# A change to a kernel

A Trainium2 kernel in raw Bass. Each change is traced through the code before it is run; then its result is given, and at the end why.

## The inputs

From the reference program:

~~~python
D_MODEL = 2048
BATCH = 1
SEQ = 256
DEPTH = 2
N_MIXERS = 2
HEAD_DIM = 128
N_QK_HEADS = D_MODEL // HEAD_DIM
N_V_HEADS = 2 * N_QK_HEADS
QK_DIM = N_QK_HEADS * HEAD_DIM
V_DIM = N_V_HEADS * HEAD_DIM
GDN_CONV_DIM = 2 * QK_DIM + V_DIM
GDN_PROJ_DIM = GDN_CONV_DIM + V_DIM + 4 * N_V_HEADS
SHORT_CONV_WIDTH = 5
CHUNK = 64
CONF_WIDTH = 31
FFN_HIDDEN = (8 * D_MODEL + 3 * 256 - 1) // (3 * 256) * 256
N_GDN_LAYERS = (DEPTH + 1) // 2
N_CONF_LAYERS = DEPTH // 2
RMS_EPS = 1e-6
LN_EPS = 1e-5
L2_EPS = 1e-6
kernel_name = "hybrid_gdn_conformer_encoder"
_drawn_inputs = setup_inputs
def setup_inputs(seed: int = 0) -> dict:
    key = jax.random.key(seed)
    ks = iter(jax.random.split(key, 32))
    f32 = jnp.float32
    nrm = lambda shape, s: jax.random.normal(next(ks), shape, f32) * s
    D = D_MODEL
    dt = jnp.exp(jax.random.uniform(next(ks), (N_GDN_LAYERS, 2, N_V_HEADS), f32,
                                    float(np.log(1e-3)), float(np.log(1e-1))))
    return {
        "x": nrm((BATCH, SEQ, D), 1.0),
        "c": nrm((BATCH, D), 1.0),
        "ada_w": nrm((DEPTH, D, 6 * D), 0.5 * D ** -0.5),
        "ada_b": nrm((DEPTH, 6 * D), 0.02),
        "norm_w": 1.0 + nrm((DEPTH, 4, D), 0.1),
        "gdn_in_w": nrm((N_GDN_LAYERS, D, GDN_PROJ_DIM), D ** -0.5),
        "gdn_conv_w": nrm((N_GDN_LAYERS, SHORT_CONV_WIDTH, GDN_CONV_DIM), SHORT_CONV_WIDTH ** -0.5),
        "gdn_A_log": jnp.log(jax.random.uniform(next(ks), (N_GDN_LAYERS, 2, N_V_HEADS), f32, 1.0, 16.0)),
        "gdn_dt_bias": dt + jnp.log(-jnp.expm1(-dt)),
        "gdn_norm_w": 1.0 + nrm((N_GDN_LAYERS, HEAD_DIM), 0.1),
        "gdn_out_w": nrm((N_GDN_LAYERS, V_DIM, D), V_DIM ** -0.5),
        "cf_pw1_w": nrm((N_CONF_LAYERS, D, 2 * D), D ** -0.5),
        "cf_pw1_b": nrm((N_CONF_LAYERS, 2 * D), 0.02),
        "cf_dw_w": nrm((N_CONF_LAYERS, CONF_WIDTH, D), CONF_WIDTH ** -0.5),
        "cf_dw_b": nrm((N_CONF_LAYERS, D), 0.02),
        "cf_ln_w": 1.0 + nrm((N_CONF_LAYERS, D), 0.1),
        "cf_ln_b": nrm((N_CONF_LAYERS, D), 0.02),
        "cf_pw2_w": nrm((N_CONF_LAYERS, D, D), D ** -0.5),
        "cf_pw2_b": nrm((N_CONF_LAYERS, D), 0.02),
        "ffn_in_w": nrm((DEPTH, D, 2 * FFN_HIDDEN), D ** -0.5),
        "ffn_out_w": nrm((DEPTH, FFN_HIDDEN, D), FFN_HIDDEN ** -0.5),
    }
def setup_inputs(seed=0):
    import zlib
    import numpy as np
    out = dict(_drawn_inputs(seed))
    spreads = {}
    factors = {'cf_pw1_b': 5.313, 'cf_dw_b': 3.037, 'cf_ln_b': 5.366, 'cf_pw2_b': 3.136}
    for name, (base, spread) in spreads.items():
        noise = np.random.default_rng([zlib.crc32(name.encode()), seed]).standard_normal(out[name].shape)
        drawn = base * np.exp(spread * noise) if base else spread * noise
        out[name] = __import__('jax').numpy.asarray(drawn.astype(out[name].dtype))
    for name, factor in factors.items():
        out[name] = (out[name] * factor).astype(out[name].dtype)
    return out
~~~

## The kernel

This version passes the check below. Parts that the changes do not touch are left out, as marked.

~~~python
import concourse.bass as bass
from concourse import mybir
from contextlib import ExitStack, contextmanager
P = 128
D = 2048
T = 256
TT = T // P
KC = D // P
NSL = 512
KT = 4
TILE = KT * NSL
HQ, HV = 16, 32
# ... lines 13 to 15 left out
NZ = VD // NSL
# ... lines 17 to 24 left out
class Tally:
    def __init__(self, sem, n=0):
        self.sem, self.n, self.off = sem, n, 0
    def inc(self, instruction):
        instruction.then_inc(self.sem, 1)
        self.n += 1
    def at(self):
        return self.n + self.off
    def wait(self, engine):
        engine.wait_ge(self.sem, self.at())
# ... lines 35 to 42 left out
def build(nc, x_in, c_in, ada_w, ada_b, norm_w, gdn_in_w, gdn_conv_w, gdn_A_log, gdn_dt_bias,
# ... lines 44 to 49 left out
    ds = bass.ds
    MUL, ADD, SUB, MIN = ALU.mult, ALU.add, ALU.subtract, ALU.min
    I32 = mybir.dt.int32
    G_QKV = 0
    G_Z = G_QKV + 4 * NQKV
    G_GO = G_Z + 4 * NZ
# ... lines 56 to 67 left out
    with stack:
        def sb(name, shape, dt=F32, at=stack):
            return at.enter_context(nc.sbuf_tensor(name, shape, dt))
        def sem(name):
            return stack.enter_context(nc.semaphore(name))
# ... lines 73 to 83 left out
        wraw = sb("wraw", [P, 4, TILE])
# ... lines 85 to 143 left out
        baT = ba[:, :, :].rearrange("p t c -> p (t c)")
        crow = kst[0:KC, 0, 0:P]
        sdec = x[:, :, :].rearrange("p t (c i j) -> p (t c) i j", c=2, i=32)
# ... lines 147 to 161 stand in the diff
        os = sb("os", [P, 4, P], at=p2a)
        osq = sb("osq", [P, 4, P], at=p2a)
# ... lines 164 to 174 stand in the diff
        o_lo = sb("o_lo", [P, HV, T], F32R, at=p2)
        yg = sb("yg", [P, TT, D], at=p2)
        dump0 = sb("dump0", [P, NSL], at=p2)
# ... lines 178 to 208 left out
        dwo = y[:, :, :].rearrange("p a (k t) -> p (a k) t", t=T)
        lnsq = aacc3[:, :, :].rearrange("p a (q n) -> p (a q) n", q=2)
# ... lines 211 to 217 stand in the diff
        ps_o = psn[:, 0:2, :].rearrange("p a (b m) -> p (a b) m", m=P)
        ps_oT = psn[:, 2:4, :]
        w_land = [sem(f"w_land{i}") for i in range(4)]
        w_hi = sem("w_hi")
        w_lo = sem("w_lo")
# ... lines 223 to 276 left out
        c_init = sem("c_init")
        c_v = sem("c_v")
        c_s = sem("c_s")
        c_p = sem("c_p")
        rows_out, rr_out = sem("rows_out"), sem("rr_out")
        s_land = sem("s_land")
        inv_out0, inv_out = sem("inv_out0"), sem("inv_out")
        qk_land, rr_land, v_land, z_land, inv_land = (sem(n) for n in ("qk_land", "rr_land", "v_land", "z_land", "inv_land"))
        kq_done = sem("kq_done")
        ex_done = sem("ex_done")
# ... lines 287 to 293 stand in the diff
        oc_ok = sem("oc_ok")
        x_done, r2_done = sem("x_done"), sem("r2_done")
# ... lines 296 to 304 left out
        pb_land = sem("pb_land")
        diag_ok, dwp_done, dwp_ok = sem("diag_ok"), sem("dwp_done"), sem("dwp_ok")
# ... lines 307 to 320 stand in the diff
                n, m = 31 - j, j + 1
                shape = [P, 4, n, m]
                tmp = stmp[:, :, 0:n * m].rearrange("p c (i k) -> p c i k", k=m)
                to = work[:, :, m:32, 0:m]
                count.wait(nc.vector)
                count.inc(nc.vector.tensor_tensor(tmp, sdec[:, :, m:32, j].unsqueeze(3).broadcast_to(shape),
                                                  work[:, :, j, 0:m].unsqueeze(2).broadcast_to(shape), MUL))
                count.wait(nc.vector)
                count.inc(nc.vector.tensor_tensor(to, to, tmp, ADD))
        def rows4(w, r0, n0):
            return w[ds(r0, KT * P), ds(n0, NSL)].rearrange("(j p) n -> p j n", p=P)
# ... lines 332 to 334 left out
        GO_ADA, at = {}, 0
# ... lines 336 to 343 left out
        def _(sp):
            def load_w(g, slot, src, dst=None, unsplit=0, raw=False):
                if raw:
                    sp.wait_ge(w_used, g - 3)
                elif not isinstance(g, int) or g >= 4:
                    sp.wait_ge(w_lo, g - 3 - unsplit)
                sp.dma_start(tile4(wraw[:, slot, :]) if dst is None else dst, src).then_inc(w_land[slot], 16)
            def load_ada(a, ring, flat, k):
                layer, part = flat
                slot = load_ada.slot
# ... lines 354 to 356 left out
                sp.dma_start(ring[:, slot, :], ada_w[layer][ds(k * P, P), ds(part * D, D)]).then_inc(a_land[slot], 16)
# ... lines 358 to 407 left out
            inv_view = d_inv.rearrange("(h t q) s i j -> h t q i s j", t=TT, q=4)
            def load_qk(h):
                sp.dma_start(qk[:, 0, :], d_qkn[ds(HQ + h, 1)].rearrange("a p t -> p (a t)")).then_inc(qk_land, 16)
                sp.dma_start(qk[:, 1, :], d_qkn[ds(h, 1)].rearrange("a p t -> p (a t)")).then_inc(qk_land, 16)
            def load_rr(h, to=rr):
                sp.dma_start(to[:, :, :].rearrange('p c t -> p (c t)'), d_rr[ds(h, 1)].rearrange("a c t -> (a c t)").partition_broadcast(P)).then_inc(rr_land, 16)
            def load_v(h):
                sp.dma_start(vt[:, :, :, :].rearrange("p t a m -> p t (a m)"),
                             d_v[:, :, ds(2 * P * h, 2 * P)].rearrange("t p n -> p t n")).then_inc(v_land, 16)
            def load_z(h):
# ... lines 418 to 427 stand in the diff
                if s + 2 < HQ:
                    sp.wait_ge(ex_done, s + 2)
                    load_rr(s + 2)
# ... lines 431 to 444 stand in the diff
                if s == 1:
                    sp.wait_ge(z_out, 16 * NZ)
                if s >= 2:
                    sp.wait_ge(og_done, s - 1)
                if 1 <= s <= HQ:
                    load_z(s - 1)
            def store_inv():
                sp.wait_ge(c_v, C_INV)
                for part, to in ((slice(0, 16), inv_out0), (slice(16, P), inv_out)):
                    for (s0, s1), src in (((2, 6), sinv[:, :]), ((6, 8), sdec[:, 0:2]), ((0, 2), sdec[:, 2:4])):
                        sp.dma_start(d_inv[part, s0:s1].rearrange("p s i j -> p (s i j)"),
                                     src[part].rearrange("p s i j -> p (s i j)")).then_inc(to, 16)
# ... lines 457 to 468 left out
            load_w(G_GO, G_GO % 4, rows4(gdn_out, 0, 0))
            sp.wait_ge(c_init, C_CONST + 1)
            sp.wait_ge(inv_out0, 48)
            load_inv(0)
            sp.wait_ge(kq_done, 1)
# ... lines 474 to 479 stand in the diff
                    sp.wait_ge(inv_out, 48)
                    sp.dma_start(x[:, :, :], x_in[0].rearrange("(t p) d -> p t d", p=P)).then_inc(x_land, 16)
            def load_ada2(m):
                load_ada(64 + m, aring2, (0, 4), m)
            sp.wait_ge(w_used, G_GO + 1)
            go_raw(4)
            sp.wait_ge(w_used, G_GO + 2)
            go_raw(5)
            sp.wait_ge(o_done, HQ)
            go_raw(3)
            sp.wait_ge(w_used, G_GO + 3)
            go_raw(6)
            sp.wait_ge(w_used, G_GO + 6)
            go_raw(7)
            for n in range(1, 4):
                for j in range(8):
                    if n == 1 and j < 4:
                        sp.wait_ge(w_used, G_GO + (4, 5, 7, 8)[j])
                        sp.dma_start(tile4(wraw[:, (G_GO + j) % 4, :]), rows4(gdn_out, j * KT * P, NSL)).then_inc(w_land[(G_GO + j) % 4], 16)
                    else:
                        load_w(G_GO + 8 * n + j, (G_GO + j) % 4, rows4(gdn_out, j * KT * P, n * NSL), unsplit=8)
# ... lines 501 to 555 left out
        def _(pe):
            mm = nc.tensor.matmul
# ... lines 558 to 560 left out
            def tile32(g, slot, ps, a, kcs, first, last, ready):
                pe.wait_ge(w_land[slot], 4 * (g - slot) + 16)
# ... lines 563 to 568 left out
            def tile(g, slot, ps, a_hi, a_lo, kcs, first, last, width=NSL, ready=None):
# ... lines 570 to 578 left out
                pe.wait_ge(w_lo, g + 1 - unsplit[0])
# ... lines 580 to 685 left out
            def gate_sums():
                pe.wait_ge(c_init, C_TRI)
# ... lines 688 to 718 left out
            def z_slice(z, par, lag1=False, lag2=None, first=False):
                S = S_Z + z
                pe.wait_ge(ps_read, S - 1)
                for j in range(4):
# ... lines 723 to 725 left out
                    if first and j == 1:
                        pe.wait_ge(qk_land, 32)
                        pe.wait_ge(conv_done, NQKV)
                        for jt in range(2):
                            i = mm(pst[:, 2 * jt:2 * jt + 2, :], qk[:, 0, jt * P:(jt + 1) * P],
# ... lines 731 to 736 left out
            for z in range(2, NZ):
                z_slice(z, z % 2, first=z == NZ - 1)
# ... lines 739 to 741 left out
            def step(s):
                par, b, e = s % 2, s - 1, s - 3
                M, A, B, C = s + 1 < HQ, s < HQ, 0 <= b < HQ, 0 <= e < HQ
                q = 1 - par
# ... lines 746 to 765 stand in the diff
                        pe.wait_ge(oT_done, e)
                    for v in range(2):
# ... lines 768 to 770 left out
                if s == HQ:
                    go_tile(GO_ORDER[0])
                if s == HQ + 1:
                    go_tile(GO_ORDER[3])
                    go_tile(GO_ORDER[4])
                if B:
                    pe.wait_ge(uc0_done, b + 1)
                    for c in range(4):
# ... lines 779 to 797 stand in the diff
                    pe.wait_ge(aq_done, s + 1)
                    for jt in range(2):
                        i = mm(psg[:, 0, jt, :], qk[:, 0, jt * P:(jt + 1) * P],
                               qk[:, :, :].rearrange("p k t -> p (k t)"), start=True, stop=True)
# ... lines 802 to 811 stand in the diff
                if B:
                    pe.wait_ge(r2_done, b + 1)
                    u_stage(b, 1, u1_done)
                if s == HQ:
                    go_tile(GO_ORDER[2])
# ... lines 817 to 826 stand in the diff
                    pe.wait_ge(aq_done, b + 1)
                    if b:
                        pe.wait_ge(oc_ok, b)
                    for t in range(TT):
                        for v in range(2):
# ... lines 832 to 839 left out
                            for n, (seg, c, o) in enumerate(terms):
                                i = mm(ps_o[:, 2 * t + v, :], dec[:, q, c, 1, seg, :], uu[:, o, c, :],
# ... lines 842 to 847 left out
            def go_tile(j):
                if j == 0:
                    pe.wait_ge(aq_done, HQ)
# ... lines 851 to 863 left out
            def ffn(f, g0, s0, n_pre):
# ... lines 865 to 874 left out
                def turn(n):
                    pe.wait_ge(ps_read, s0 + 6 * n + 2)
# ... lines 877 to 962 left out
        def _(dve):
            tt, ts, stt = nc.vector.tensor_tensor, nc.vector.tensor_scalar, nc.vector.scalar_tensor_tensor
            unsplit = [0]
            def lo(g, j):
                dve.wait_ge(w_hi, g + 1 - unsplit[0])
                tt(wlo[:, j % 2, :], wraw[:, j % 4, :], whi[:, j % 2, :].bitcast(F32), SUB).then_inc(w_lo, 1)
            def ada(a, par, ring, acc, k, first=False):
# ... lines 970 to 973 left out
                else:
                    dve.wait_ge(a_used, a)
                    stt(acc, ring[:, par, :], c, acc, MUL, ADD).then_inc(a_used, 1)
            def mod_add(n, flat):
                dve.wait_ge(a_fin, n)
                tt(mod[:, ds(flat, 1), :].rearrange("p a k -> p (a k)"), psn[:, 0, 0:KC],
                   vec[:, ds(NV_ADAB + flat * KC, KC)], ADD).then_inc(mod_ok, 1)
            def pre(n, xn, hi, lo_, hfb, mods, low0, weights=None):
                dve.wait_ge(mod_ok, mods)
                stt(aff[:, n, :], mod[:, 3 * n + 1, :], 1.0, vec[:, NV_NORM + 2 * n * KC:NV_NORM + (2 * n + 1) * KC],
                    ADD, MUL).then_inc(aff_ok, 1)
# ... lines 985 to 1017 left out
            def post_col(n, j, yb, cw):
                dve.wait_ge(yq_ok, 8 * n + 2 * j + 2)
                yj = yb[:, :, j * NSL:(j + 1) * NSL]
                tt(yj, yj, cw[:, j * NSL:(j + 1) * NSL].unsqueeze(1).broadcast_to([P, TT, NSL]), MUL).then_inc(yc_ok, 1)
            def post(n, yb, cw):
                r = st[:, 2 * n + 1, :]
                dve.wait_ge(yq_ok, 8 * (n + 1))
                nc.vector.tensor_reduce(r, spart[:, :, :], axis=AX, op=ADD).then_inc(yr_ok, 1)
# ... lines 1026 to 1037 left out
            for n in range(2):
                for k in range(KC):
# ... lines 1040 to 1049 left out
                    else:
                        dve.wait_ge(a_used, a)
                        stt(aacc[:, n, :], aring0[:, a % 4, :], cond[:, k:k + 1], aacc[:, n, :], MUL, ADD).then_inc(a_used, 1)
# ... lines 1053 to 1055 left out
            tt(vec[:, NV_C:NV_C + KC], psn[:, 0, 0:KC], vec[:, NV_ADAB + KC:NV_ADAB + 2 * KC], ADD).then_inc(half_ok, 1)
            dve.wait_ge(half_ok, 1)
            dve.wait_ge(a_used, 2 * KC)
            tt(mod[:, 1, :], psn[:, 2, 0:KC], vec[:, NV_C:NV_C + KC], ADD).then_inc(mod_ok, 1)
            dve.wait_ge(mod_ok, 2)
            stt(aff[:, 0, :], mod[:, 1, :], 1.0, vec[:, NV_NORM:NV_NORM + KC], ADD, MUL).then_inc(aff_ok, 1)
# ... lines 1062 to 1086 left out
            def gate_a():
# ... lines 1088 to 1092 left out
                pr.wait(dve)
# ... lines 1094 to 1097 left out
            def gate_b():
                dve.wait_ge(c_s, 4)
                pr.wait(dve)
                pr.inc(stt(bt[:, 2].rearrange(flat), bt[:, 0].rearrange(flat), 0.0, bt[:, 1].rearrange(flat), MIN, SUB))
                pr.wait(dve)
# ... lines 1103 to 1120 left out
            def decay():
# ... lines 1122 to 1128 left out
                pr.wait(dve)
# ... lines 1130 to 1132 left out
            def decay_kk(cs):
                dve.wait_ge(skk_land, 16)
                dve.wait_ge(c_s, 7)
                for c in cs:
                    s1 = sdec[:, c].rearrange("p i j -> p (i j)")
                    pr.inc(stt(s1, skk[:, :, :].rearrange("p i j -> p (i j)"), -1.0, s1, MUL, MUL))
            def inverse_back():
                pr.wait(dve)
# ... lines 1141 to 1199 left out
            def decay_sums(h):
                dve.wait_ge(rr_land, 16 * (h + 1))
                if h > 1:
                    dve.wait_ge(d1_done, h - 1)
                for c in range(4):
                    for seg, t, kind, tj in ((0, 0, 0, 0), (2, 1, 0, 1), (1, 1 - c // 2, 1, c // 2)):
                        to, row = exb[:, h % 2, c, :, seg, :], (rr if h else rr0)[:, 2 * c:2 * c + 2, t * P:(t + 1) * P]
# ... lines 1207 to 1213 left out
            for n in range(4 * NZ):
# ... lines 1215 to 1219 left out
                if n == 4:
                    assert pr.n == C_DEC
                    dve.wait_ge(c_init, C_SINV)
# ... lines 1223 to 1235 left out
                if n == 27:
                    assert not left
                    dve.wait_ge(c_init, C_CONST)
                    decay_sums(0)
            kqs = psg[:, 0, :, :].rearrange("p t (k n) -> p t k n", k=2)
            kq0 = pst[:, :, :].rearrange("p (t k) n -> p t k n", t=2)
            def decayed(h, kind, done):
                kqf = kqs if h else kq0
                for d in range(2):
                    n = 2 - 2 * d
                    f = dec[:, h % 2, 2 * d:2 * d + 2, kind].rearrange("p c s m -> p c (s m)")
                    for to, kq in ((f[:, :, d * P:(d + 2) * P], kqf[:, d, kind, :]),
                                   (f[:, :, n * P:(n + 1) * P], kqf[:, 1 - d, kind, (1 - d) * P:(2 - d) * P])):
                        i = tt(to, to, kq.unsqueeze(1).broadcast_to(list(to.shape)), MUL)
                i.then_inc(done, 1)
            def keys(h):
# ... lines 1252 to 1265 stand in the diff
                decayed(h, 1, aq_done)
            def step(s):
                par, b, g = s % 2, s - 1, s - 2
                M, A, B, C = s + 1 < HQ, s < HQ, 0 <= b < HQ, 0 <= g < HQ
                if M:
                    decay_sums(s + 1)
                if A:
                    if s:
# ... lines 1274 to 1281 stand in the diff
                    ts(oms[:, 1, :], oms[:, 0, :], 1.0 / P, RMS_EPS, MUL, ADD).then_inc(oms_done, 1)
                    dve.wait_ge(oms_done, 2 * g + 1)
                    if g:
                        dve.wait_ge(ors_done, 12 * g)
                    ts(oms[:, 2, :].bitcast(I32), oms[:, 1, :].bitcast(I32), -0.5, float(0x5f3759df), MUL, ADD
                       ).then_inc(oms_done, 1)
                if B:
                    dve.wait_ge(rv_done, b + 1)
                    dve.wait_ge(x_done, b + 1)
                    for d in range(2):
                        r = rv[:, b % 2, 1, 2 * d:2 * d + 2, :]
                        i = tt(r, r, ps_a[:, 2 * d:2 * d + 2, :], SUB)
# ... lines 1294 to 1303 stand in the diff
                if C:
                    dve.wait_ge(ors_done, 12 * (g + 1))
# ... lines 1306 to 1308 left out
                    dve.wait_ge(z_land, 16 * (g + 1))
# ... lines 1310 to 1314 left out
            dve.wait_ge(inv_out0, 48)
            dve.wait_ge(inv_out, 48)
            dve.wait_ge(kk_out, 16 * 4 * 4)
            dve.wait_ge(z_out, 16 * NZ)
            for s in range(HQ + 2):
                step(s)
            dve.wait_ge(oT_done, HQ)
# ... lines 1322 to 1328 left out
            for n in range(1, 4):
                for j in range(8):
# ... lines 1331 to 1333 left out
                    for m in GO_ADA[n, j]:
                        if m == 0:
                            dve.wait_ge(w_used, G_GO + 8)
# ... lines 1337 to 1345 left out
            def ffn(f, g0, s0):
                nm = GRP * f
                def mul(n, S, g_end):
# ... lines 1349 to 1352 left out
                    tt(gg[:, :, :], psg[:, (s0 + 1) % 2], sg[:, :, :], MUL).then_inc(ps_read, 1)
                def g_low(n):
                    dve.wait_ge(g_hi_ok, nm + n + 1)
                    tt(g_lo[:, :, :], pst[:, :, :], g_hi[:, :, :].bitcast(F32), SUB).then_inc(g_lo_ok, 1)
                def y_sum(S, g_end, par, j, n):
# ... lines 1358 to 1360 left out
                    tt(yj, psg[:, (s0 + par) % 2], yj, ADD).then_inc(ps_read, 1)
# ... lines 1362 to 1468 left out
            lv.wait(dve)
# ... lines 1470 to 1480 left out
            lv.wait(dve)
            lv.inc(tt(dev2, lnst[:, 0, :], lnst[:, 0, :], MUL))
            lv.wait(dve)
# ... lines 1484 to 1487 left out
            def scale(q):
# ... lines 1489 to 1492 left out
            lv.wait(dve)
# ... lines 1494 to 1497 left out
            lv.wait(dve)
            scale(0)
            for q in range(1, 4):
                center(q)
                lv.wait(dve)
# ... lines 1503 to 1535 left out
        def _(act):
            av = nc.scalar.activation
            def hi(g, j, free=True):
# ... lines 1539 to 1541 left out
                av(whi[:, j % 2, :], wraw[:, j % 4, :], ACT.Copy).then_inc(w_hi, 1)
            dump = psg[:, :, :, :].rearrange("p a b n -> p (a b n)")
            def squares(n, ready):
                for t in range(TT):
# ... lines 1546 to 1548 left out
                    av(st[:, 2 * n, t:t + 1], st[:, 2 * n, t:t + 1], ACT.Sqrt, scale=1.0 / D, bias=epsr[:, 1:2]).then_inc(rt_ok, 1)
# ... lines 1550 to 1558 left out
            def out_root(n):
                act.wait_ge(yr_ok, 2 * n + 1)
                av(st[:, 2 * n + 1, :], st[:, 2 * n + 1, :], ACT.Sqrt, scale=1.0 / D, bias=epsr[:, 1:2]).then_inc(yrt_ok, 1)
            def root_table():
                av(epsr[:, 3:4], epsr[:, 2:3], ACT.Sqrt)
            def pre(n, hi_, hfb, low0):
                act.wait_ge(aff_ok, n + 1)
                def odd(q):
# ... lines 1567 to 1569 left out
                    for j in range(4):
                        kc = 4 * q + j
                        i = av(hfb[:, kc, :] if hi_ is None else hfb[:, 1, j, :], psn[:, j, :], ACT.Identity, bias=mod[:, 3 * n, kc:kc + 1],
                               scale=aff[:, n, kc:kc + 1])
                    i.then_inc(hf_s, 1)
                def high(q):
                    act.wait_ge((hf_v, hf_s)[q % 2], 2 * n + q // 2 + 1)
                    av(hi_[:, 4 * q:4 * q + 4, :], hfb[:, q % 2], ACT.Copy).then_inc(pre_hi, 1)
# ... lines 1578 to 1593 left out
            for t in range(TT):
                av(st[:, 0, t:t + 1], st[:, 0, t:t + 1], ACT.Sqrt, scale=1.0 / D, bias=epsr[:, 1:2]).then_inc(rt_ok, 1)
# ... lines 1596 to 1601 left out
            for t in range(TT):
                act.wait_ge(rs_ok, t + 1)
                av(y1[:, t, :], x[:, t, :], ACT.Copy, scale=st[:, 0, t:t + 1]).then_inc(xn_ok, 1)
            for q in range(4):
                act.wait_ge(pre_tr, q + 1)
                av(xT[:, 4 * q:4 * q + 4, :], (pst, psn)[q % 2][:, :, :], ACT.Copy).then_inc(xt_ok, 1)
# ... lines 1608 to 1615 left out
            def high(q):
                act.wait_ge((hf_v, hf_s)[q % 2], q // 2 + 1)
                av(h_hi[:, 4 * q:4 * q + 4, :], xT[:, 4 * q:4 * q + 4, :], ACT.Copy).then_inc(pre_hi, 1)
# ... lines 1619 to 1641 left out
            def qk_norm(s):
                act.wait_ge(ln_done, s + 1)
                av(rn[:, :, :], rn[:, :, :], ACT.Exp, scale=-0.5).then_inc(rn_done, 1)
            def v_back(s):
                act.wait_ge(vb_done, s - 7)
                act.wait_ge(kn_out, 16 * s)
                av(kn[:, :, :], psn[:, :, :], ACT.Copy).then_inc(vb_ev, 1)
            def evac(s, par):
# ... lines 1650 to 1656 left out
                av(ev[:, par, :, :], psg[:, (1 + par) % 2, :, :], ACT.Copy).then_inc(ps_read, 1)
            def z_evac(z, par):
# ... lines 1659 to 1664 left out
                av(ev[:, par, :, :], psg[:, (1 + par) % 2, :, :], ACT.Silu).then_inc(ps_read, 1)
# ... lines 1666 to 1682 left out
            def kk_evac(n):
# ... lines 1684 to 1687 left out
                for q in range(4):
                    r = slice(32 * q, 32 * q + 32)
                    av(kks[r, :, :, :], blocks[r, :, :, r], ACT.Copy).then_inc(kk_ev, 1)
            pr = Tally(c_s)
            def gate_a():
# ... lines 1693 to 1695 left out
                pr.wait(act)
                pr.inc(av(bt1, bt1, ACT.Exp, scale=-1.0))
                pr.wait(act)
# ... lines 1699 to 1722 left out
            def decays(h, kind, done):
                for c in range(4):
                    i = av(dec[:, h % 2, c, kind].rearrange("p s m -> p (s m)"),
                           exb[:, h % 2, c, kind].rearrange("p s m -> p (s m)"), ACT.Exp)
                i.then_inc(done, 1)
            def step(s):
                par, b, g, e = s % 2, s - 1, s - 2, s - 3
                M, A, B, C, E = s + 1 < HQ, s < HQ, 0 <= b < HQ, 0 <= g < HQ, 0 <= e < HQ
                if C:
# ... lines 1732 to 1734 left out
                    av(os[:, :, :], ps_o, ACT.Copy, scale=float(P) ** -0.5).then_inc(oc_ok, 1)
                if B:
                    act.wait_ge(u0_done, b + 1)
                    if b:
# ... lines 1739 to 1748 stand in the diff
                        act.wait_ge(oms_done, 2 * g)
                    for n in range(4):
                        i = av(osq[:, n, :], os[:, n, :], ACT.Square, accum_out=oms[:, 0, n:n + 1])
                    i.then_inc(osq_done, 1)
                if E:
                    act.wait_ge(ot_done, e + 1)
                    av(oT[:, 2 * e:2 * e + 2, :], ps_oT, ACT.Copy).then_inc(oT_done, 1)
                if A:
                    act.wait_ge(v_land, 16 * (s + 1))
                    if s > 1:
                        act.wait_ge(u1_done, s - 1)
                    for o in range(2):
                        for d in range(2):
                            t = o if d == 0 else 1 - o
                            for v in range(2):
                                c = 2 * d + v
                                i = av(rv[:, par, o, c, :], vt[:, t, v, :], ACT.Copy, scale=beta[:, t, c, s:s + 1])
# ... lines 1766 to 1771 left out
                if A:
                    act.wait_ge(y2_done, s + 1)
                    av(yb2[:, :, :, :], ps_y, ACT.Copy, scale=-1.0).then_inc(y2_ok, 1)
                if B:
                    act.wait_ge(u1_done, b + 1)
                    av(uu[:, 1, :, :], ps_a, ACT.Copy).then_inc(uc1_done, 1)
# ... lines 1778 to 1785 stand in the diff
                        act.wait_ge(o_done, s)
                    decays(s + 1, 1, d1_done)
# ... lines 1788 to 1791 left out
            act.wait_ge(inv_out0, 48)
            act.wait_ge(inv_out, 48)
            act.wait_ge(kk_out, 16 * 4 * 4)
            for s in range(HQ + 3):
                step(s)
            act.wait_ge(oT_done, HQ)
            for q in range(8):
                av(o_hi[:, 4 * q:4 * q + 4, :], oT[:, 4 * q:4 * q + 4, :], ACT.Copy).then_inc(osp_hi, 1)
            def y_evac(n):
                act.wait_ge(w_used, G_GO + 8 * n + 8)
                av(yg[:, :, n * NSL:(n + 1) * NSL], psg[:, (S_GO + n) % 2, :, :], ACT.Copy).then_inc(ps_read, 1)
            act.wait_ge(w_used, G_GO)
# ... lines 1804 to 1818 left out
            def ffn(f, g0, s0):
                nm = GRP * f
                def gate(S, par, g_end):
                    act.wait_ge(w_used, g_end)
                    act.wait_ge(ps_read, S)
                    av(sg[:, :, :], psg[:, (s0 + par) % 2], ACT.Silu).then_inc(ps_read, 1)
                def g_high(n):
                    act.wait_ge(g_tr, nm + n + 1)
                    av(g_hi[:, :, :], pst[:, :, :], ACT.Copy).then_inc(g_hi_ok, 1)
# ... lines 1828 to 1864 left out
            def half(n, which):
# ... lines 1866 to 1868 left out
                av(ev4[:, which, :, :], psg[:, (S_P1 + which) % 2], ACT.Copy).then_inc(ps_read, 1)
# ... lines 1870 to 1903 left out
            for q in range(4):
# ... lines 1905 to 1907 left out
                for j in range(4):
                    kc = 4 * q + j
                    i = av(hf3[:, q % 2, j, :], dwo[:, kc, :], ACT.Silu, bias=vec[:, V_LNB + kc:V_LNB + kc + 1],
                           scale=vec[:, V_LNW + kc:V_LNW + kc + 1])
                i.then_inc(ln_s, 1)
                act.wait_ge(ln_s, 6 + 2 * q)
                av(h_hi3[:, 4 * q:4 * q + 4, :], hf3[:, q % 2], ACT.Copy).then_inc(ln_s, 1)
# ... lines 1915 to 1929 left out
        def _(pool):
            ms, sel = nc.gpsimd.memset, nc.gpsimd.affine_select
            ms(ident[:, :], 0.0).then_inc(init, 1)
# ... lines 1933 to 1935 left out
            ms(stage[:, :, :], 0.0).then_inc(init, 1)
            ms(ones[:, :], 1.0).then_inc(init, 1)
            for n, e in enumerate((L2_EPS, RMS_EPS, 1.0)):
                ms(epsr[:, n:n + 1], e).then_inc(init, 1)
# ... lines 1940 to 1942 left out
            pr.wait(pool)
# ... lines 1944 to 1950 left out
            pool.dma_start(srow[:, :, :], d_rows.rearrange("(c h) (b i) -> (h b) c i", h=HQ, i=32)).then_inc(s_land, 16)
            for c in range(8):
                pool.dma_start(d_rr[:, c, :], rows[HQ * c:HQ * (c + 1), :]).then_inc(rr_out, 16)
            with pool.Fori(0, 8) as s:
# ... lines 1955 to 1958 left out
                pool.dma_start(d_qkn[ds(4 * s, 4)].rearrange("b p t -> p b t"), kn[:, :, :]).then_inc(kn_out, 16)
# ... lines 1960 to 1963 left out
            def store_z(z, par):
# ... lines 1965 to 1971 left out
                pool.dma_start(d_z[:, :, ds(z * NSL, NSL)].rearrange("t p n -> p t n"), zw[:, :, :]).then_inc(z_out, 16)
            pool.wait_ge(kn_out, 16 * 8)
            def load_kst(n):
                pool.dma_start(kst[:, :, :], d_qkn[ds(HQ + 4 * n, 4)].rearrange("b p t -> p b t")).then_inc(kst_land, 16)
# ... lines 1976 to 1991 left out
            pr.inc(ms(sinv[:, :], 0.0))
            pr.wait(pool)
            pr.inc(ms(sinv[:, :].rearrange("p c i j -> p c (i j)")[:, :, 0:1024:33], 1.0))
            assert pr.n == C_SINV
# ... lines 1996 to 2001 left out
            pr.inc(ms(tri0[:, :, :], 0.0))
            pr.wait(pool)
            for d in range(2):
# ... lines 2005 to 2023 stand in the diff
                               allow_slow_non_contiguous=True).then_inc(cw_out, 16)
                pool.wait_ge(cw_out, 16 * (n + 1))
# ... lines 2026 to 2028 left out
            for h in range(2, HQ + 2):
                pool.wait_ge(oms_done, 2 * (h - 2) + 2)
                m, r, a = (oms[:, n, :] for n in (1, 2, 3))
                for _ in range(3):
                    nr.wait(pool)
                    nr.inc(nc.gpsimd.tensor_tensor(a, r, r, MUL))
                    nr.wait(pool)
                    nr.inc(nc.gpsimd.tensor_tensor(a, a, m, MUL))
                    nr.wait(pool)
                    nr.inc(nc.gpsimd.tensor_scalar(a, a, -0.5, 1.5, MUL, ADD))
                    nr.wait(pool)
# ... lines 2040 to 2062 left out
~~~

## The check

Each version is built for the chip and then run in the instruction-level simulator with its race detector on. The run must end, and the outputs must be finite and agree with the reference within bounds. A version can fail by a data race, a semaphore race, a deadlock, NaN or inf, wrong values, a read of memory that it has not written, or a refusal by the build. The simulator fills memory that was never written with NaN and refuses most reads of bytes that still belong to an earlier tile.

## Change 1, to the kernel above

~~~diff
--- before.py
+++ after.py
@@ -147,15 +147,15 @@
         stmp = skk[:, :, :].rearrange("p (c a) j -> p c (a j)", c=4)
         p2 = ExitStack()
         p2a = ExitStack()
-        t64 = sb("t64", [P, 2, 4, TT, P], at=p2a)
+        inv_b = sb("inv_b", [P, 8, TT, P], at=p2a)
         rv = sb("rv", [P, 2, 2, 4, P], at=p2a)
-        lm = sb("lm", [P, 4, TT, P], at=p2a)
+        nat_c = sb("nat_c", [P, 4, TT, P], at=p2a)
         tri0 = sb("tri0", [P, 2, P], at=p2a)
-        m64 = sb("m64", [P, 2, P], at=p2a)
+        sb("core_gap", [P, 2, P], at=p2a)
         exb = sb("exb", [P, 2, 4, 2, 3, P], at=p2a)
         qk = sb("qk", [P, 2, T], at=p2a)
         vt = sb("vt", [P, TT, 2, P], at=p2a)
-        tnb = sb("tnb", [P, 2, TT, 64], at=p2a)
+        wtc = sb("wtc", [P, 2, TT, 64], at=p2a)[:, :, :, 0:32]
         yb2 = sb("yb2", [P, 2, TT, 64], at=p2a)
         zt = sb("zt", [P, TT, 2, P], at=p2a)
         dec = sb("dec", [P, 2, 4, 2, 3, P], at=p2a)
@@ -164,11 +164,16 @@
         og = sb("og", [P, 4, P], at=p2a)
         oms = sb("oms", [P, 4, 4], at=p2a)
         free_slot = wraw[:, (G_GO + 3) % 4, :].rearrange("p (a b c m) -> p a b c m", a=2, b=4, c=TT)
-        wt = free_slot[:, 0]
+        trn_c = free_slot[:, 0]
         uu = free_slot[:, 1].rearrange("p b c m -> p (b c m)").rearrange("p (o c m) -> p o c m", o=2, c=4)
         rr = wraw[:, (G_GO + 1) % 4, :].rearrange("p (c t) -> p c t", t=T)
         rr0 = exb[:, 1].rearrange("p c k s m -> p (c k s m)")[:, 1024:3072].rearrange("p (c t) -> p c t", t=T)
-        inv = wraw[:, (G_GO + 2) % 4, :].rearrange("p (s t m) -> p s t m", s=8, t=TT)
+        inv_a = wraw[:, (G_GO + 2) % 4, :].rearrange("p (s t m) -> p s t m", s=8, t=TT)
+        inv_of = tuple(h % 3 for h in range(HQ - 1)) + (1,)
+        natural = tuple((inv_a[:, 0:4], inv_b[:, 0:4], nat_c)[n] for n in inv_of)
+        turned = tuple((inv_a[:, 4:8], inv_b[:, 4:8], trn_c)[n] for n in inv_of)
+        inv_last = tuple(max((g for g in range(h) if inv_of[g] == inv_of[h]), default=None) for h in range(HQ))
+        inv_at = tuple(16 * sum(16 if n == 2 else 8 for n in inv_of[:h + 1]) for h in range(HQ))
         oT = sb("oT", [P, HV, T], at=p2a)
         p2a.close()
         o_hi = sb("o_hi", [P, HV, T], F32R, at=p2)
@@ -211,7 +216,8 @@
         psg = stack.enter_context(nc.psum_tensor("psg", [P, 2, TT, NSL], F32))
         pst = stack.enter_context(nc.psum_tensor("pst", [P, 4, T], F32))
         psn = stack.enter_context(nc.psum_tensor("psn", [P, 4, T], F32))
-        ps_w = psg[:, 1, :, :].rearrange("p a (b m) -> p (a b) m", m=P)
+        ps_w, ps_t = (psg[:, 1, n, 0:P].rearrange("p (v t m) -> p v t m", v=2, t=TT) for n in range(2))
+        ps_tn = pst[:, 2, 0:P].rearrange("p (v t m) -> p v t m", v=2, t=TT)
         ps_a = pst[:, 0:2, :].rearrange("p a (b m) -> p (a b) m", m=P)
         ps_n = pst[:, 2, :].rearrange("p (v t m) -> p v t m", v=2, t=TT)
         ps_y = pst[:, 3, :].rearrange("p (v t m) -> p v t m", v=2, t=TT)
@@ -287,7 +293,6 @@
         d0_done, d1_done = sem("d0_done"), sem("d1_done")
         la_done = sem("la_done")
         aq_done = sem("aq_done")
-        lm_done = sem("lm_done")
         w_done, wt_done, t_done, t64_done = (sem(n) for n in ("w_done", "wt_done", "t_done", "t64_done"))
         rv_done = sem("rv_done")
         u0_done, u1_done, uc0_done, uc1_done = (sem(n) for n in ("u0_done", "u1_done", "uc0_done", "uc1_done"))
@@ -307,14 +312,17 @@
         out_sem = sem("out_sem")
         C_G, C_ROWT, C_ROWS, C_SUB, C_DEC = 5, 13, 14, 17, 21
         C_INV = C_DEC + 2 * 31 + 2
-        C_TRI, C_SINV, C_CONST = 5, 7, 15
+        C_TRI, C_SINV, C_CONST = 5, 7, 10
         block = stack.enter_context(nc.Block())
         def first(d):
             return slice(64 * d, 64 * d + 64)
         def second(d):
             return first(1 - d)
-        def slot_of(a, c):
-            return 4 * a + (c + 2) % 4
+        def slot_of(c):
+            return (c + 2) % 4
+        def halves(d, b):
+            return slice(b + 32 * d, b + 32 * d + 32), slice(b + 32 - 32 * d, b + 64 - 32 * d)
+        QUADS = ((0, 0), (1, 0), (0, 64), (1, 64))
         def invert(count, js):
             work = sinv[:, :]
             for j in js:
@@ -418,10 +426,15 @@
                 sp.dma_start(zt[:, :, :, :].rearrange("p t a m -> p t (a m)"),
                              d_z[:, :, ds(2 * P * h, 2 * P)].rearrange("t p n -> p t n")).then_inc(z_land, 16)
             def load_inv(h):
-                for t in range(TT):
-                    for q in range(4):
-                        sp.dma_start(inv[32 * q:32 * q + 32, :, t, 32 * q:32 * q + 32],
-                                     inv_view[ds(h, 1), t, q].rearrange("a i s j -> (a i) s j")).then_inc(inv_land, 16)
+                if inv_of[h] == 2:
+                    parts = ((natural[h], 0, 4), (turned[h], 4, 8))
+                else:
+                    parts = (((inv_a, inv_b)[inv_of[h]], 0, 8),)
+                for to, s0, s1 in parts:
+                    for t in range(TT):
+                        for q in range(4):
+                            sp.dma_start(to[32 * q:32 * q + 32, :, t, 32 * q:32 * q + 32],
+                                         inv_view[ds(h, 1), t, q, :, s0:s1].rearrange("a i s j -> (a i) s j")).then_inc(inv_land, 16)
             def go_raw(j):
                 sp.dma_start(tile4(wraw[:, (G_GO + j) % 4, :]), rows4(gdn_out, j * KT * P, 0)).then_inc(w_land[(G_GO + j) % 4], 16)
             def core_loads(s):
@@ -431,14 +444,18 @@
                 if s + 2 == HQ:
                     sp.wait_ge(ex_done, HQ)
                     go_raw(1)
-                if s + 1 == HQ:
-                    sp.wait_ge(t64_done, HQ)
+                    sp.wait_ge(u1_done, 13)
                     go_raw(2)
                 if s + 1 < HQ:
                     sp.wait_ge(rv_done, s + 1)
                     load_v(s + 1)
-                    sp.wait_ge(t64_done, s + 1)
-                    load_inv(s + 1)
+                if s + 2 < HQ - 1:
+                    if inv_last[s + 2] is not None:
+                        sp.wait_ge(u1_done, inv_last[s + 2] + 1)
+                    load_inv(s + 2)
+                if s + 1 == HQ - 1:
+                    sp.wait_ge(u1_done, inv_last[HQ - 1] + 1)
+                    load_inv(HQ - 1)
                 if s + 2 < HQ:
                     sp.wait_ge(kq_done, s + 2)
                     load_qk(s + 2)
@@ -474,6 +491,8 @@
             load_qk(1)
             sp.wait_ge(w_lo, G_GO - 2)
             load_rr(1)
+            sp.wait_ge(c_init, C_CONST + 4)
+            load_inv(1)
             for s in range(HQ + 1):
                 core_loads(s)
                 if s == 3:
@@ -746,20 +765,20 @@
                 def u_stage(h, o, done):
                     for c in range(4):
                         t = o if c < 2 else 1 - o
-                        i = mm(ps_a[:, c, :], t64[:, h % 2, c, t, :], rv[:, h % 2, o, c, :], start=True, stop=True)
+                        i = mm(ps_a[:, c, :], turned[h][:, slot_of(c), t, :], rv[:, h % 2, o, c, :], start=True, stop=True)
                     i.then_inc(done, 1)
                 if A:
                     if s == 0:
                         pe.wait_ge(ps_read, S_GO)
-                    pe.wait_ge(inv_land, 128 * (s + 1))
-                    if s:
-                        pe.wait_ge(t64_done, s)
-                    for d in range(2):
-                        pe.wait_ge(lm_done, 2 * s + d + 1)
-                        for c in (2 * d, 2 * d + 1):
-                            for t in range(TT):
-                                i = mm(ps_w[:, 2 * c + t, :], lm[:, c, t, :], inv[:, slot_of(0, c), t, :], start=True, stop=True)
-                        i.then_inc(w_done, 1)
+                    pe.wait_ge(inv_land, inv_at[s])
+                    pe.wait_ge(la_done, s + 1)
+                    for v in range(2):
+                        for t in range(TT):
+                            for d, b0 in QUADS:
+                                f, g = halves(d, b0)
+                                i = mm(ps_w[g, v, t, :], dec[f, par, 2 * d + v, 0, 2 * t, g], natural[s][f, slot_of(2 * d + v), t, f],
+                                       start=True, stop=True)
+                    i.then_inc(w_done, 1)
                 if C:
                     pe.wait_ge(og_done, e + 1)
                     if e:
@@ -779,19 +798,24 @@
                         i = mm(ps_a[:, c, :], dec[:, q, c, 0, 1, :], uu[:, 0, c, :], start=True, stop=True)
                     i.then_inc(x_done, 1)
                 if A:
-                    pe.wait_ge(wt_done, 2 * s + 2)
+                    pe.wait_ge(wt_done, s + 1)
                     if s == 0:
                         pe.wait_ge(aq_done, 1)
                     else:
                         pe.wait_ge(t128_ok, s)
-                    for c in range(4):
-                        f = first(c // 2)
+                    for v in range(2):
                         for t in range(TT):
-                            i = mm(ps_n[f, c % 2, t, :], inv[f, slot_of(1, c), t, f], wt[f, c, t, f], start=True, stop=True)
+                            for d in range(2):
+                                _, g = halves(d, 64 * d)
+                                i = mm(ps_tn[g, v, t, :], turned[s][g, slot_of(2 * d + v), t, g], wtc[g, v, t, :], start=True, stop=True)
                     i.then_inc(tn_done, 1)
-                    for c in range(4):
+                    if s:
+                        pe.wait_ge(t64_done, s)
+                    for v in range(2):
                         for t in range(TT):
-                            i = mm(ps_w[:, 2 * c + t, :], wt[:, c, t, :], inv[:, slot_of(1, c), t, :], start=True, stop=True)
+                            for d, b0 in QUADS:
+                                f, g = halves(d, b0)
+                                i = mm(ps_t[f, v, t, :], wtc[g, v, t, :], turned[s][g, slot_of(2 * d + v), t, g], start=True, stop=True)
                     i.then_inc(t_done, 1)
                 if M:
                     pe.wait_ge(qk_land, 32 * (s + 2))
@@ -802,10 +826,12 @@
                     i.then_inc(kq_done, 1)
                 if A:
                     pe.wait_ge(tn_ok, s + 1)
-                    for c in range(4):
-                        f, g = first(c // 2), second(c // 2)
+                    for v in range(2):
                         for t in range(TT):
-                            i = mm(ps_y[g, c % 2, t, :], dec[f, par, c, 0, 2 * t, g], tnb[f, c % 2, t, :], start=True, stop=True)
+                            for d in range(2):
+                                f, g = first(d), second(d)
+                                i = mm(ps_y[g, v, t, :], dec[f, par, 2 * d + v, 0, 2 * t, g], natural[s][f, slot_of(2 * d + v), t, f],
+                                       start=True, stop=True)
                     i.then_inc(y2_done, 1)
                 if s == HQ:
                     go_tile(GO_ORDER[1])
@@ -817,10 +843,11 @@
                 if A:
                     pe.wait_ge(y2_ok, s + 1)
                     pe.wait_ge(t64_done, s + 1)
-                    for c in range(4):
-                        f, g = first(c // 2), second(c // 2)
+                    for v in range(2):
                         for t in range(TT):
-                            i = mm(ps_n[f, c % 2, t, :], yb2[g, c % 2, t, :], t64[g, par, c, t, g], start=True, stop=True)
+                            for d in range(2):
+                                f, g = first(d), second(d)
+                                i = mm(ps_n[f, v, t, :], yb2[g, v, t, :], turned[s][g, slot_of(2 * d + v), t, g], start=True, stop=True)
                     i.then_inc(t2_done, 1)
                 if B:
                     pe.wait_ge(uc1_done, b + 1)
@@ -1252,14 +1279,6 @@
                 dve.wait_ge(kq_done, h + 1)
                 dve.wait_ge(d0_done, h + 1)
                 decayed(h, 0, la_done)
-                dve.wait_ge(la_done, h + 1)
-                if h:
-                    dve.wait_ge(w_done, 2 * h)
-                for d in range(2):
-                    for v in range(2):
-                        i = tt(lm[:, 2 * d + v, :, :], dec[:, h % 2, 2 * d + v, 0, 0:3:2, :],
-                               m64[:, d:d + 1, :].broadcast_to([P, TT, P]), MUL)
-                    i.then_inc(lm_done, 1)
             def queries(h):
                 dve.wait_ge(kq_done, h + 1)
                 dve.wait_ge(d1_done, h + 1)
@@ -1274,8 +1293,8 @@
                         queries(s)
                     dve.wait_ge(tn_done, s + 1)
                     for d in range(2):
-                        f, slot = first(d), slot_of(0, 2 * d)
-                        i = tt(tnb[f], ps_n[f], inv[f, slot:slot + 2, :, f], ADD)
+                        (lead, rest), slot = halves(d, 64 * d), slot_of(2 * d)
+                        i = nc.vector.tensor_copy(natural[s][rest, slot:slot + 2, :, lead], ps_tn[rest])
                     i.then_inc(tn_ok, 1)
                 if C:
                     dve.wait_ge(osq_done, g + 1)
@@ -1294,10 +1313,9 @@
                     i.then_inc(r2_done, 1)
                 if A:
                     dve.wait_ge(t_done, s + 1)
-                    for d in range(2):
-                        slot = slot_of(1, 2 * d)
-                        i = tt(t64[:, par, 2 * d:2 * d + 2].rearrange("p c t m -> p (c t) m"), ps_w[:, 4 * d:4 * d + 4],
-                               inv[:, slot:slot + 2].rearrange("p c t m -> p (c t) m"), ADD)
+                    for d, b0 in QUADS:
+                        (lead, rest), slot = halves(d, b0), slot_of(2 * d)
+                        i = nc.vector.tensor_copy(turned[s][lead, slot:slot + 2, :, rest], ps_t[lead])
                     i.then_inc(t64_done, 1)
                 if M:
                     keys(s + 1)
@@ -1739,10 +1757,8 @@
                         act.wait_ge(o_done, b)
                     av(uu[:, 0, :, :], ps_a, ACT.Copy).then_inc(uc0_done, 1)
                 if A:
-                    for d in range(2):
-                        act.wait_ge(w_done, 2 * s + d + 1)
-                        av(wt[:, 2 * d:2 * d + 2].rearrange("p c t m -> p (c t) m"), ps_w[:, 4 * d:4 * d + 4], ACT.Copy
-                           ).then_inc(wt_done, 1)
+                    act.wait_ge(w_done, s + 1)
+                    av(wtc, ps_w, ACT.Copy, scale=-1.0).then_inc(wt_done, 1)
                 if C:
                     act.wait_ge(oc_ok, g + 1)
                     if g:
@@ -1778,8 +1794,8 @@
                 if A:
                     act.wait_ge(t2_done, s + 1)
                     for d in range(2):
-                        f, r = first(d), second(d)
-                        i = av(t64[f, par, 2 * d:2 * d + 2, :, r], ps_n[f], ACT.Copy)
+                        f, r, slot = first(d), second(d), slot_of(2 * d)
+                        i = av(turned[s][f, slot:slot + 2, :, r], ps_n[f], ACT.Copy)
                     i.then_inc(t128_ok, 1)
                 if M:
                     if s:
@@ -2005,19 +2021,18 @@
                 sign = 1 - 2 * d
                 pr.inc(sel(out=tri0[:, d, :], in_=tri0[:, d, :], compare_op=ALU.is_ge, fill=-1000.0, base=0,
                            pattern=[[sign, P]], channel_multiplier=-sign))
-            pr.inc(ms(m64[:, :, :], 0.0))
-            pr.wait(pool)
-            for d in range(2):
-                for b in (0, 64):
-                    r = b + 32 * d
-                    pr.inc(ms(m64[r:r + 32, d, b + 32 - 32 * d:b + 64 - 32 * d], -1.0))
-                    pr.wait(pool)
             assert pr.n == C_CONST
             for z in range(2, NZ - 1):
                 store_z(z, z % 2)
             pool.wait_ge(w_lo, G_GO - 1)
-            pr.inc(ms(inv[:, :, :, :], 0.0))
+            pr.inc(ms(inv_a[:, :, :, :], 0.0))
             store_z(7, 1)
+            pr.inc(ms(nat_c[:, :, :, :], 0.0))
+            pool.wait_ge(w_lo, G_GO)
+            pr.inc(ms(trn_c[:, :, :, :], 0.0))
+            pool.wait_ge(inv_out0, 48)
+            pool.wait_ge(inv_out, 48)
+            pr.inc(ms(inv_b[:, :, :, :], 0.0))
             def cw(n, dst, ready):
                 pool.wait_ge(cwc_ok, n + 1)
                 pool.dma_start(d_cw[n].rearrange("(k p) -> p k", p=P), cwc[:, n, :],
~~~

### Trace

1. Hunks in order.
 - Buffers: `t64`→`inv_b` (2048 floats), `lm`→`nat_c` (1024), `m64`→`core_gap` (256), `tnb`→`wtc`. Each pair has the same size, so no offset moves.
 - Views: `trn_c` in free_slot half 0, `inv_a` in wraw slot G_GO+2; tables `inv_of`, `natural`, `turned`, `inv_last`, `inv_at`.
 - PSUM: `ps_w` and `ps_t` in the two banks of psg[:,1]; `ps_tn` in pst[:,2].
 - `lm_done` removed; C_CONST 15→10; `slot_of`, `halves` and `QUADS`.
 - SP: `load_inv` with 8 or 16 DMAs on `inv_land`; new waits in `core_loads`; an early `load_inv(1)`.
 - PE: 32-wide matmuls for w, tn and t; y2, t2 and u read `natural`/`turned`.
 - DVE: the `lm` block goes; tn and t become copies. ACT: `wtc` with scale −1, `turned` at t2. Pool: m64 fills go; four memsets follow C_CONST.

2. Tables. `inv_of` is 0,1,2,0,1,2,…, with head 12→0, 13→1, 14→2, 15→1. `inv_at` is 128, 256, 512, 640, and so on. `inv_last[15]`=13. Loads run 0, 1, then `core_loads(s)` loads s+2 for s=0..12, none at 13, and head 15 at s=14. All heads are loaded once and in order, so the cumulative counts agree with issue order.

3. Does C_CONST still count? The m64 block held 1 memset plus 2×2 memsets, five in all; 15−5=10. Afterwards inv_a is 11, nat_c 12, trn_c 13, inv_b 14. `load_inv(0)` waits C_CONST+1, which is inv_a; `load_inv(1)` waits C_CONST+4, which covers all the rest. Pool's memset of trn_c waits `w_lo` at G_GO, so the last Z weight has been split before its slot is cleared. Closed.

4. Is the algebra kept? The old mask had −1 on rows b+32d and columns b+32−32d, exactly `f`, `g` of `halves(d, b)`. The new w block is dec[f,g]ᵀ·natural[f,f], and ACT copies it with `scale=-1.0`. The old t added inv to a block that is zero outside [f,g], so copying `ps_t[lead]` into `turned[s][lead, …, rest]` is the same. tn gives natural[rest, lead] for the block at 64d: d=0 rows 32:64, d=1 rows 64:96. y2 then reads natural[f,…,f] over 64 rows. `slot_of(0)`=2 and `slot_of(2)`=0 give adjacent pairs for v. The other triangle stays zero from the memset, since reloads rewrite only the diagonal 32-blocks. Values hold.

5. PSUM. Does the ACT read of all of `ps_w` meet unwritten partitions? QUADS gives g = 32:64, 0:32, 96:128, 64:96, so all four quadrants are written. Each quadrant is written by one row tile f only, so no two row tiles meet in one bank × quadrant. `ps_t` waits `t64_done` s; `ps_w` of s+1 follows PE's own `wt_done` wait. `ps_n` and `ps_y` share a bank: y2 waits `tn_ok`, t2 waits `y2_ok`, and the next tn waits `t128_ok`. Operand starts are 0/32/64/96, which the Trainium skill's TensorE page lists as tile positions. Closed.

6. Are buffers reused too early? `load_inv(3)` into inv_a at s=1 waits `u1_done` 1, head 0's last PE read of turned. At s=14 `go_raw(2)` overwrites inv_a after `u1_done` 13, which is head 12, the last with inv_of 0. `load_inv(15)` waits 14, head 13. Head 15's load comes in core_loads(14), and u1_done 14 comes from PE step 14, which does not need head 15. No cycle. `wtc` is rewritten after the next `w_done`, behind PE's tn and t reads of the previous step.

7. d_inv reads. Eight partitions serve a head, so `inv_out0` (partitions 0:16) covers heads 0 and 1. `load_inv(2)` at s=0 follows `rv_done` 1, and ACT waited `inv_out` 48 before its steps. Closed.

8. Removed lm waits: PE now has `pe.wait_ge(la_done, s + 1)` before reading dec. Its dec reads for w lie before y2's reads of the same kind in PE order, so any guard that covers y2 covers them. Closed.

9. `inv_land` itself. Before, `load_inv(s+1)` followed `sp.wait_ge(t64_done, s + 1)`, which lies behind PE's `inv_land` wait for head s. At most one head was in flight. Is that still so? SP issues `load_inv(0)`, then waits `kq_done` 1, `w_lo` G_GO−2 and `c_init` 14. kq_done 1 can come from the z phase's `first and j == 1` matmul; w_lo and c_init come from DVE and Pool. Pool's printed waits between are `w_lo`, inv_out0 and inv_out. None waits for load 0 to land or for PE's `pe.wait_ge(inv_land, inv_at[0])`.
 So eight DMAs of head 0 and eight of head 1 can be in flight while PE waits for 128. Head 1's increments can fill that count: for example 7×16 from head 0 plus 16 from head 1.

10. Could later waits restore order? At s=0, `rv_done` 1 lies behind ACT's `w_done` 1 wait, so PE has passed 128; that says nothing about load 1. `load_inv(2)` has `inv_last[2]` = None and adds 16 DMAs with no wait. PE at step 1 waits 256 while heads 1 and 2 may both be in flight. At s=1, `load_inv(3)` waits u1_done 1, issued by PE in step 1 after its 256 wait, but head 2 may still be in flight while PE step 2 waits 512. The overlap recurs until the ring ends.

11. Does one SP queue order them? The Trainium skill's DMA page states that completion is not FIFO per issuing engine, and that with two DMAs in flight on one semaphore a wait can pass before the earlier one has landed; it asks for one semaphore per in-flight slot. These 32-partition transfers are spread over several engines, so the warning applies. The printed kernel elsewhere keeps to it: `w_land` has four semaphores, `inv_out0` and `inv_out` are split, and qk, v and z reload only behind a consumer. `inv_land` now breaks this.

12. Weighing. Values, banks, space, aliasing and deadlock close. The remaining fault is the intermediate wait on `inv_land`, reached first at PE step 0 with 128: increments of different heads can meet it. A read of blocks not yet landed would be the consequence, but the ambiguous wait itself comes first. The forecast is a semaphore race, with room for a pass if the detector takes one queue's DMAs as ordered.

Verdict before the run: it fails with a semaphore race (chance of passing: 27 in 100).

### Result

The version failed with a semaphore race.

~~~text
SemaphoreRace: SP (I-374) increments semaphore 183:inv_land from 128 to 144 and is not ordered after PE (I-3935)'s wait for it >= 128, which can be met by SP (I-360) (incremented it to 16), SP (I-361) (incremented it to 32), SP (I-362) (incremented it to 48), SP (I-363) (incremented it to 64), SP (I-364) (incremented it to 80), SP (I-365) (incremented it to 96), SP (I-366) (incremented it to 112), SP (I-367) (incremented it to 128) and also by SP (I-361) (incremented it to 32), SP (I-362) (incremented it to 48), SP (I-363) (incremented it to 64), SP (I-364) (incremented it to 80), SP (I-365) (incremented it to 96), SP (I-366) (incremented it to 112), SP (I-367) (incremented it to 128) and this update: on hardware the wait may pass after either.
~~~

## Trying a fix

Step 9 found this fault. SP's I-360 to I-367 are head 0's eight DMAs; I-374, which takes `inv_land` from 128 to 144, is head 1's first. PE's I-3935 waits for 128. Each of the three buffers needs its own semaphore and count.

~~~diff
--- before.py
+++ after.py
@@ -174,5 +174,5 @@
         turned = tuple((inv_a[:, 4:8], inv_b[:, 4:8], trn_c)[n] for n in inv_of)
         inv_last = tuple(max((g for g in range(h) if inv_of[g] == inv_of[h]), default=None) for h in range(HQ))
-        inv_at = tuple(16 * sum(16 if n == 2 else 8 for n in inv_of[:h + 1]) for h in range(HQ))
+        inv_at = tuple(16 * sum(16 if n == 2 else 8 for n in inv_of[:h + 1] if n == inv_of[h]) for h in range(HQ))
         oT = sb("oT", [P, HV, T], at=p2a)
         p2a.close()
@@ -288,5 +288,6 @@
         s_land = sem("s_land")
         inv_out0, inv_out = sem("inv_out0"), sem("inv_out")
-        qk_land, rr_land, v_land, z_land, inv_land = (sem(n) for n in ("qk_land", "rr_land", "v_land", "z_land", "inv_land"))
+        qk_land, rr_land, v_land, z_land = (sem(n) for n in ("qk_land", "rr_land", "v_land", "z_land"))
+        inv_land = [sem(f"inv_land{i}") for i in range(3)]
         kq_done = sem("kq_done")
         ex_done = sem("ex_done")
@@ -435,5 +436,5 @@
                         for q in range(4):
                             sp.dma_start(to[32 * q:32 * q + 32, :, t, 32 * q:32 * q + 32],
-                                         inv_view[ds(h, 1), t, q, :, s0:s1].rearrange("a i s j -> (a i) s j")).then_inc(inv_land, 16)
+                                         inv_view[ds(h, 1), t, q, :, s0:s1].rearrange("a i s j -> (a i) s j")).then_inc(inv_land[inv_of[h]], 16)
             def go_raw(j):
                 sp.dma_start(tile4(wraw[:, (G_GO + j) % 4, :]), rows4(gdn_out, j * KT * P, 0)).then_inc(w_land[(G_GO + j) % 4], 16)
@@ -771,5 +772,5 @@
                     if s == 0:
                         pe.wait_ge(ps_read, S_GO)
-                    pe.wait_ge(inv_land, inv_at[s])
+                    pe.wait_ge(inv_land[inv_of[s]], inv_at[s])
                     pe.wait_ge(la_done, s + 1)
                     for v in range(2):
~~~

Each semaphore now counts one buffer: 128 per head for buffers 0 and 1, 256 for buffer 2. A reload waits `u1_done` of that buffer's last head, which PE signals after its landing wait, so no later increment can fill it. Two more semaphores should fit. The risks are a left-out use of `inv_land`, or a data race between the new memsets or `wtc` and an earlier buffer on the same bytes, which the first error could have hidden. Chance of passing: 72 in 100.

The patched version passed the check.

The run confirms that counting each buffer on its own semaphore clears the race and that no second fault shows in the simulator; the patched version was not run on a chip. The patch cures the fault: a buffer's next load follows its previous head's `u1_done`, which PE signals after its landing wait. It keeps the early loads and the overlap of heads, and costs two more semaphores. No run tested the four hunks apart.

## Why change 1 failed

The deciding rule rests on the Trainium skill's DMA page: when two DMAs in flight share a semaphore, a wait for the earlier one's count can pass before the earlier one has landed, so the later load must be ordered after that wait or after the increments that it counted, or have its own semaphore. Before the change, `sp.wait_ge(t64_done, s + 1)` ahead of `load_inv(s + 1)` placed each load behind PE's landing wait for the previous head. After the change, head 1's load follows only waits on `kq_done`, `w_lo` and `c_init`, and none of them places it behind PE's landing wait for head 0. Among the later loads up to head 14's, the `inv_last` waits protect buffer reuse, not the previous head's count.

The trace in hindsight. The forecast was right. Step 9 decided it, and its example has the form that the message prints. Step 11 supplied the rule that one SP queue does not order completions. Step 9 leaned on printed waits, since lines between were left out; the message confirms that nothing there orders I-374 after PE's wait. The result settles step 12's doubt: the detector does not take the increments of these DMAs on `inv_land` as ordered by their one queue. Step 10's later overlaps are the same slip, not separately reported; the patched version separates them too.

To carry over. When two loads increment one semaphore, check that the later load is ordered after the wait for the earlier one's count, or after the increments that this wait counted. If it is ordered after neither, as when a prefetch is moved earlier, give each load in flight its own semaphore. A wait that protects buffer reuse does not order the landing counts of different buffers, unless its signal comes behind the wait for the earlier load's count or the increments that this wait counted.
